# A change to a kernel

A Trainium2 kernel in Tile for eight cores. Each change is traced through the code before it is run; then its result is given, and at the end why.

## The inputs

From the reference program:

~~~python
D_MODEL = 1024
BATCH = 1
SEQ = 1024
DEPTH = 2
N_A_LAYERS = DEPTH // 2
N_B_LAYERS = DEPTH - N_A_LAYERS
INNER_A = 2 * D_MODEL
HEADS_A = 4
HEAD_DIM_A = INNER_A // HEADS_A
QKV_BLOCK = 4
CONV_K = 4
CHUNK = 64
HEAD_DIM_B = 128
HEADS_B = D_MODEL // HEAD_DIM_B
INNER_B = HEADS_B * HEAD_DIM_B
GROUPS_B = ((128, 1), (512, 4), (2048, 16))
N_GROUPS_B = len(GROUPS_B)
BLOCK_B = 128
ALPHA = (2 * DEPTH) ** 0.25
BETA = (8 * DEPTH) ** -0.25
LN_EPS = 1e-5
kernel_name = 'yoco_mlstm_dilated_swa_deepnorm'
_drawn_inputs = setup_float32
def setup_float32(seed: int = 0) -> dict:
    key = jax.random.key(0)
    ks = jax.random.split(key, 20)
    nrm = jax.random.normal
    f32 = jnp.float32
    x = nrm(ks[0], (BATCH, SEQ, D_MODEL), f32)
    ln_g = 1.0 + 0.02 * nrm(ks[1], (DEPTH, D_MODEL), f32)
    ln_b = 0.02 * nrm(ks[2], (DEPTH, D_MODEL), f32)
    a_w_in = nrm(ks[3], (N_A_LAYERS, D_MODEL, 3 * INNER_A), f32) * D_MODEL ** -0.5
    a_conv_w = nrm(ks[4], (N_A_LAYERS, CONV_K, INNER_A), f32) * CONV_K ** -0.5
    a_conv_b = 0.02 * nrm(ks[5], (N_A_LAYERS, INNER_A), f32)
    nblk = INNER_A // QKV_BLOCK
    a_wq = nrm(ks[6], (N_A_LAYERS, nblk, QKV_BLOCK, QKV_BLOCK), f32) * QKV_BLOCK ** -0.5
    a_wk = nrm(ks[7], (N_A_LAYERS, nblk, QKV_BLOCK, QKV_BLOCK), f32) * QKV_BLOCK ** -0.5
    a_wv = nrm(ks[8], (N_A_LAYERS, nblk, QKV_BLOCK, QKV_BLOCK), f32) * QKV_BLOCK ** -0.5
    a_w_if = nrm(ks[9], (N_A_LAYERS, 3 * INNER_A, 2 * HEADS_A), f32) * (3 * INNER_A) ** -0.5
    a_b_if = jnp.concatenate([0.1 * nrm(ks[10], (N_A_LAYERS, HEADS_A), f32),
                              jnp.linspace(3.0, 6.0, HEADS_A, dtype=f32)[None]
                              + 0.1 * nrm(ks[11], (N_A_LAYERS, HEADS_A), f32)], axis=-1)
    a_gn_g = 1.0 + 0.02 * nrm(ks[12], (N_A_LAYERS, INNER_A), f32)
    a_skip = 1.0 + 0.02 * nrm(ks[13], (N_A_LAYERS, INNER_A), f32)
    a_w_out = nrm(ks[14], (N_A_LAYERS, INNER_A, D_MODEL), f32) * INNER_A ** -0.5 * BETA
    b_w_kv = nrm(ks[15], (D_MODEL, 2 * N_GROUPS_B * INNER_B), f32) * D_MODEL ** -0.5
    b_w_in = nrm(ks[16], (N_B_LAYERS, D_MODEL, (N_GROUPS_B + 1) * INNER_B), f32) * D_MODEL ** -0.5
    b_w_out = nrm(ks[17], (N_B_LAYERS, INNER_B, D_MODEL), f32) * INNER_B ** -0.5 * BETA
    return {'x': x, 'ln_g': ln_g, 'ln_b': ln_b, 'a_w_in': a_w_in, 'a_conv_w': a_conv_w, 'a_conv_b': a_conv_b,
            'a_wq': a_wq, 'a_wk': a_wk, 'a_wv': a_wv, 'a_w_if': a_w_if, 'a_b_if': a_b_if, 'a_gn_g': a_gn_g,
            'a_skip': a_skip, 'a_w_out': a_w_out, 'b_w_kv': b_w_kv, 'b_w_in': b_w_in, 'b_w_out': b_w_out}
def setup_float32(seed=0):
    import zlib
    import numpy as np
    out = dict(_drawn_inputs(seed))
    spreads = {}
    factors = {'a_conv_b': 7.979, 'a_gn_g': 8.0, 'a_skip': 8.0}
    for name, (base, spread) in spreads.items():
        noise = np.random.default_rng([zlib.crc32(name.encode()), seed]).standard_normal(out[name].shape)
        drawn = base * np.exp(spread * noise) if base else spread * noise
        out[name] = __import__('jax').numpy.asarray(drawn.astype(out[name].dtype))
    for name, factor in factors.items():
        out[name] = (out[name] * factor).astype(out[name].dtype)
    return out
def setup_inputs():
    return {k: jnp.asarray(v).astype(jnp.bfloat16) for k, v in setup_float32(0).items()}
~~~

## The kernel

This version passes the check below.

~~~python
from contextlib import ExitStack
import numpy as np
import ml_dtypes
from concourse import mybir
import concourse.bass as bass
from concourse.replica_groups import get_hbm_peer
F32 = mybir.dt.float32
BF = mybir.dt.bfloat16
ACT = mybir.ActivationFunctionType
OP = mybir.AluOpType
AX = mybir.AxisListType
ENG = mybir.EngineType
GROUPS = [list(range(8))]
ALPHA = float((2 * 2) ** 0.25)
LN_EPS = 1e-5
NEG = -1e30
DIL = (1, 4, 16)
LNEXP = "natural_log_exp_and_others"
SILU = "silu_and_others"
def input_shard_spec():
    return {}
def _bias_table():
    t = np.zeros((8, 128, 3, 256), np.float32)
    p = np.arange(128)[:, None]
    c = np.arange(256)[None, :]
    for h in range(8):
        slope = 2.0 ** -(h + 1)
        for g, dil in enumerate(DIL):
            if g < 2:
                j = p + 128 - c
                ok = (j >= 0) & (j <= 128)
            else:
                j = 32 + p // 4 - c // 4
                ok = (j >= 0) & (p % 4 == c % 4)
            t[h, :, g] = np.where(ok, -slope * (j * dil), NEG)
    return t.astype(ml_dtypes.bfloat16)
def _perm_tables():
    p = np.arange(128)[:, None]
    q = np.arange(128)[None, :]
    fwd = np.zeros((128, 4, 128), np.float32)
    for c in range(4):
        fwd[:, c] = (q % 4 == c) & (q // 4 == p % 32)
    bwd = fwd.transpose(2, 1, 0).copy()
    tmask = np.zeros((128, 4, 4), np.float32)
    tmask[np.arange(128), :, np.arange(128) // 32] = 1.0
    return np.concatenate([fwd.reshape(128, -1), bwd.reshape(128, -1), tmask.reshape(128, -1)], 1).astype(ml_dtypes.bfloat16)
def _const_table():
    ident = np.eye(128, dtype=np.float32)
    bd = np.zeros((128, 32, 4), np.float32)
    bd[np.arange(128), np.arange(128) // 4] = 1.0
    return np.concatenate([ident, bd.reshape(128, 128)], 1).astype(ml_dtypes.bfloat16)
def _core_table():
    t = np.zeros((8, 128, 265), np.float32)
    row = np.arange(128) % 8
    for c in range(8):
        h = c // 2
        t[c, :, 0:128] = (row == h)[:, None]
        t[c, :, 128:256] = (row == 4 + h)[:, None]
        t[c, :, 256 + (c // 2) * 2:256 + (c // 2) * 2 + 2] = 0.5
        t[c, 8:16, 264] = -1.0
    return t.astype(ml_dtypes.bfloat16)
def kernel(tc, ins, outs):
    nc = tc.nc
    pid = nc.partition_id()
    own = pid * 256
    hb = pid * 128
    x_d = ins["x"][0]
    w_in = ins["a_w_in"][0].rearrange("(k p) (g c) -> p k g c", p=128, g=3)
    bias_tab = nc.inline_tensor(_bias_table(), name="bias_tab")
    perm_tab = nc.inline_tensor(_perm_tables(), name="perm_tab")
    const_tab = nc.inline_tensor(_const_table(), name="const_tab")
    core_tab = nc.inline_tensor(_core_table(), name="core_tab")
    with (
        tc.sbuf_pool(name="per", bufs=1) as per,
        tc.sbuf_pool(name="wk", bufs=2) as wk,
        tc.psum_pool(name="pmm", bufs=4) as pmm,
        tc.psum_pool(name="pac", bufs=2) as pac,
        tc.psum_pool(name="psm", bufs=2) as psm,
        tc.manual_schedule(engines={ENG.PE, ENG.Activation, ENG.SP}),
        ExitStack() as stack,
    ):
        def T(shape, dt, name, tag=None):
            return per.tile(shape, dt, name=name, tag=tag or name)
        early_cm = tc.sbuf_pool(name="early", bufs=1)
        early = early_cm.__enter__()
        def E(shape, dt, name):
            return early.tile(shape, dt, name=name)
        xT = T([128, 2, 8, 512], BF, "xT")
        w_own = E([128, 8, 256], BF, "w_own")
        w_zo = T([128, 8, 2, 256], BF, "w_zo")
        const = T([128, 256], BF, "const")
        core = T([128, 265], BF, "core")
        prow = E([6, 256], BF, "prow")
        lrow = E([32, 128], BF, "lrow")
        wqk = E([128, 2, 3, 4], BF, "wqk")
        wif = E([128, 3, 2, 8], BF, "wif")
        bif = T([16, 1], BF, "bif")
        gng = T([128, 256], BF, "gng")
        wifv = ins["a_w_if"][0].rearrange("(s r) g -> s r g", s=3)
        for i in range(2):
            nc.scalar.dma_start(out=w_own[:, 4 * i:4 * i + 4, :], in_=w_in[:, 4 * i:4 * i + 4, 0, bass.ds(own, 256)])
        nc.gpsimd.dma_start(out=const[:], in_=const_tab[:, :])
        nc.gpsimd.dma_start(out=prow[0:4, :], in_=ins["a_conv_w"][0][:, bass.ds(own, 256)])
        for i, nm in enumerate(("a_conv_b", "a_skip")):
            nc.gpsimd.dma_start(out=prow[4 + i:5 + i, :], in_=ins[nm][0:1, bass.ds(own, 256)])
        for tb in range(2):
            for k in range(8):
                q = nc.scalar if k % 2 else nc.sync
                q.dma_start_transpose(out=xT[:, tb, k, :], in_=x_d[tb * 512:tb * 512 + 512, k * 128:(k + 1) * 128])
        for i, nm in enumerate(("a_wq", "a_wk", "a_wv")):
            nc.gpsimd.dma_start(out=wqk[:, :, i, :], in_=ins[nm][0].rearrange("n i j -> (n i) j")[bass.ds(own, 256), :].rearrange("(c p) j -> p c j", p=128))
        for s in range(3):
            nc.gpsimd.dma_start(out=wif[:, s], in_=wifv[s, bass.ds(own, 256), :].rearrange("(c p) g -> p c g", p=128))
        nc.gpsimd.dma_start(out=core[:], in_=core_tab[bass.ds(pid, 1), :, :].rearrange("o p a -> (o p) a"))
        for d in range(2):
            nc.gpsimd.dma_start(out=bif[8 * d:8 * d + 8, :], in_=ins["a_b_if"][0].rearrange("(g o) -> g o", o=1))
        nc.sync.dma_start(out=w_zo[:, :, 0, :], in_=w_in[:, :, 1, bass.ds(own, 256)])
        nc.sync.dma_start(out=w_zo[:, :, 1, :], in_=w_in[:, :, 2, bass.ds(own, 256)])
        for i, nm in enumerate(("ln_g", "ln_b")):
            nc.sync.dma_start(out=lrow[16 * i:16 * i + 16, :], in_=ins[nm].rearrange("l (c p) -> (l c) p", p=128))
        nc.sync.dma_start(out=gng[:], in_=ins["a_gn_g"][0][bass.ds(own, 256)].partition_broadcast(128))
        xTo = T([128, 2, 8, 64], BF, "xTo")
        for H in range(2):
            nc.sync.dma_start(out=xTo[:, H], in_=xT[:, H, :, bass.ds(pid * 64, 64)])
        wout = [T([128, 16, 1024], BF, "woutA", "wout"), None]
        wB = T([128, 8, 10, 128], BF, "wB")
        bias = T([128, 3, 256], BF, "bias")
        perm = T([128, 1040], BF, "perm")
        queued = []
        def bulk(out, in_):
            d = nc.sync.dma_start(out=out, in_=in_)
            if len(queued) >= 2:
                tc.add_manual_dep(d.ins, queued[-2].ins.name,
                                  mybir.DependencyInfo(mybir.DependencyClass.Sync, mybir.DependencyReason.DATA),
                                  reason="bulk load in flight")
            queued.append(d)
        ident = const[:, 0:128]
        bdm = const[:, 128:256]
        gsel = core[:, 0:256].rearrange("p (a b) -> p a b", a=2)
        pmk = T([128, 8], F32, "pmk")
        nm16 = T([16, 1], F32, "nm16")
        nc.scalar.preload_act_table_set(SILU)
        onesm = T([128, 128], BF, "onesm")
        nc.vector.memset(onesm[:], 1.0)
        onesd = T([128, 128], BF, "onesd")
        nc.vector.memset(onesd[:], 1.0 / 1024)
        zeros = T([128, 512], BF, "zeros")
        nc.vector.memset(zeros[:], 0.0)
        one1 = T([1, 1], F32, "one1")
        nc.vector.memset(one1[:], 1.0)
        epsb = T([128, 1], F32, "epsb")
        nc.vector.memset(epsb[:], LN_EPS)
        xm = E([128, 2, 1032], BF, "xm")
        nc.vector.memset(xm[:, :, 0:8], 0.0)
        xc = E([128, 2, 1024], BF, "xc")
        prm = T([128, 2, 6], F32, "prm")
        lnf = T([128, 2, 2, 8], F32, "lnf")
        pp6 = psm.tile([128, 2, 6], BF, tag="sm", name="pp6")
        for c in range(2):
            nc.tensor.transpose(pp6[:, c, :], prow[:, c * 128:c * 128 + 128], ident[0:6, 0:6])
        nc.vector.tensor_copy(prm[:], pp6[:])
        pxs = [pmm.tile([128, 512], F32, tag="mm", name="pxm%d" % c) for c in range(4)]
        def xm_mm(tb, k):
            for c in range(2):
                nc.tensor.matmul(pxs[2 * tb + c][:], lhsT=w_own[:, k, c * 128:c * 128 + 128],
                                 rhs=xT[:, tb, k, :], start=(k == 0), stop=(k == 7))
        def xm_copy(tb):
            nc.scalar.copy(xm[:, 0, 8 + tb * 512:520 + tb * 512], pxs[2 * tb][:])
            nc.vector.tensor_copy(xm[:, 1, 8 + tb * 512:520 + tb * 512], pxs[2 * tb + 1][:])
        dg = E([128, 2, 4, 128], BF, "dg")
        for c in range(2):
            for kk in range(4):
                nc.vector.tensor_scalar(dg[:, c, kk, :], ident, prm[:, c, kk:kk + 1], None, OP.mult)
        def conv_pe(c, tb):
            a = pac.tile([128, 512], F32, tag="ac", name="cvp")
            for kk in range(4):
                o = 5 + kk + tb * 512
                nc.tensor.matmul(a[:], lhsT=dg[:, c, kk, :], rhs=xm[:, c, o:o + 512], start=(kk == 0), stop=(kk == 3))
            nc.scalar.activation(xc[:, c, tb * 512:(tb + 1) * 512], a[:], ACT.Silu, bias=prm[:, c, 4:5])
        def conv(c, tb):
            a = early.tile([128, 512], F32, tag="cva", name="cva", bufs=2)
            o = 8 + tb * 512
            nc.vector.tensor_scalar(a[:], xm[:, c, o:o + 512], prm[:, c, 3:4], None, OP.mult)
            for kk in range(3):
                s = o - 3 + kk
                nc.vector.scalar_tensor_tensor(a[:], xm[:, c, s:s + 512], prm[:, c, kk:kk + 1], a[:], OP.mult, OP.add)
            return a
        def conv_act(c, tb, a):
            nc.scalar.activation(xc[:, c, tb * 512:(tb + 1) * 512], a[:], ACT.Silu, bias=prm[:, c, 4:5])
        MT = E([128, 2, 3, 128], BF, "MT")
        for c in range(2):
            nc.vector.tensor_tensor(
                MT[:, c].rearrange("p s (n j) -> p s n j", j=4),
                bdm.rearrange("p (o n j) -> p o n j", o=1, j=4).broadcast_to([128, 3, 32, 4]),
                wqk[:, c].rearrange("p s (o j) -> p s o j", o=1).broadcast_to([128, 3, 32, 4]), OP.mult)
        wif16 = E([128, 3, 2, 2, 8], BF, "wif16")
        nc.vector.tensor_copy(wif16[:].rearrange("p s c d g -> p (s c) d g"),
                              wif[:].rearrange("p s c (o g) -> p (s c) o g", o=1).broadcast_to([128, 6, 2, 8]))
        nc.vector.tensor_copy(nm16[:], core[0:16, 264:265])
        nc.vector.tensor_copy(pmk[:], core[:, 256:264])
        bif8 = T([16, 1], F32, "bif8")
        nc.vector.tensor_scalar(bif8[:], bif[:], 0.125, None, OP.mult)
        skd = T([128, 2, 128], BF, "skd")
        for c in range(2):
            nc.vector.tensor_scalar(skd[:, c, :], ident, prm[:, c, 5:6], None, OP.mult)
        for k in range(8):
            xm_mm(0, k)
        xm_copy(0)
        for k in range(4):
            xm_mm(1, k)
        M = E([128, 2, 3, 128], BF, "M")
        for c in range(2):
            pt = psm.tile([128, 3, 128], BF, tag="sm", name="ptM")
            for s in range(3):
                nc.tensor.transpose(pt[:, s, :], MT[:, c, s, :], ident)
            nc.vector.tensor_copy(M[:, c], pt[:])
        for c in range(2):
            conv_pe(c, 0)
        weff = T([128, 2, 2, 16], BF, "weff")
        pw = psm.tile([128, 2, 2, 16], F32, tag="sm", name="pw")
        w16 = lambda s, c: wif16[:, s, c].rearrange("p d g -> p (d g)")
        for c in range(2):
            nc.tensor.matmul(pw[:, c, 0, :], lhsT=MT[:, c, 0, :], rhs=w16(0, c), start=True, stop=False)
            nc.tensor.matmul(pw[:, c, 0, :], lhsT=MT[:, c, 1, :], rhs=w16(1, c), start=False, stop=True)
            nc.tensor.matmul(pw[:, c, 1, :], lhsT=MT[:, c, 2, :], rhs=w16(2, c), start=True, stop=True)
        nc.vector.tensor_copy(weff[:], pw[:])
        for k in range(4, 8):
            xm_mm(1, k)
        th = T([128, 8, 256], BF, "th")
        gz = T([128, 8, 256], BF, "gz")
        sxz = T([128, 8, 256], BF, "sxz")
        def zo_mm(tb):
            pz = pmm.tile([128, 512], F32, tag="mm", name="pz")
            for k in range(8):
                nc.tensor.matmul(pz[:], lhsT=xT[:, tb // 4, k, (tb % 4) * 128:(tb % 4) * 128 + 128],
                                 rhs=w_zo[:, k].rearrange("p a b -> p (a b)"), start=(k == 0), stop=(k == 7))
            return pz
        def zo_act(tb, pz):
            zs = wk.tile([128, 256], BF, tag="zs", name="zs", bufs=4)
            nc.scalar.activation(zs[:], pz[:, 0:256], ACT.Silu)
            nc.scalar.activation(th[:, tb, :], pz[:, 256:512], ACT.Tanh, scale=0.5)
            nc.gpsimd.tensor_tensor(gz[:, tb, :], zs[:], gng[:], OP.mult)
            return zs
        def zo_skip(tb, zs):
            nc.vector.tensor_tensor(sxz[:, tb, :], sxz[:, tb, :], zs[:], OP.mult)
        gsend = E([16, 1024], BF, "gsend")
        gall = [E([128, 512], BF, "gall%d" % H) for H in range(2)]
        qk = T([128, 2, 2, 4, 512], BF, "qk", "qk")
        def gates(tb):
            ts = slice(tb * 512, tb * 512 + 512)
            pg = psm.tile([16, 512], F32, tag="sm", name="pg")
            for c in range(2):
                nc.tensor.matmul(pg[:], lhsT=weff[:, c, 0, :], rhs=xc[:, c, ts], start=(c == 0), stop=False)
                nc.tensor.matmul(pg[:], lhsT=weff[:, c, 1, :], rhs=xm[:, c, 8 + tb * 512:520 + tb * 512], start=False, stop=(c == 1))
            gf = early.tile([16, 512], F32, tag="gf", name="gf")
            nc.vector.tensor_scalar(gf[:], pg[:], bif8[:], None, OP.add)
            gh = early.tile([16, 512], BF, tag="gh", name="gh")
            nc.vector.tensor_copy(gh[:], gf[:])
            nc.vector.scalar_tensor_tensor(gsend[:, ts], gh[:], nm16[:], gf[:], OP.mult, OP.add)
            for c in range(2):
                pq = pmm.tile([128, 512], F32, tag="mm", name="pq")
                nc.tensor.matmul(pq[:], lhsT=M[:, c, 0, :], rhs=xc[:, c, ts], start=True, stop=True)
                nc.scalar.copy(qk[:, tb, 0, c, :], pq[:])
                pk = pmm.tile([128, 512], F32, tag="mm", name="pk")
                nc.tensor.matmul(pk[:], lhsT=M[:, c, 1, :], rhs=xc[:, c, ts], start=True, stop=True)
                nc.scalar.mul(qk[:, tb, 0, 2 + c, :], pk[:], 512.0 ** -0.5)
            with tc.collective(replica_groups=GROUPS, shared_outs=[gall[tb][:], qk[:, tb, 1]], sems=2) as cc:
                r0, r1 = cc.sems
                cc.remote_dma_broadcast_einops(gall[tb][:], gsend[:, ts], remote_sem=r0, repeat="R p f -> S (R p) f")
                cc.wait_inc(r0, 16, acquire=[gall[tb][:]])
                for arm in tc.SwitchCoreId([ENG.Pool], n=128):
                    peer = get_hbm_peer(arm.pa)
                    cc.remote_dma(qk[:, tb, 1], qk[:, tb, 0], remote_sem=r1, pid=peer.peer_pid, routing_id=peer.peer_routing_id,
                                  dma_engine_mask=peer.peer_dma_mask)
                cc.wait_inc(r1, 16, acquire=[qk[:, tb, 1]])
        V = T([128, 8, 264], BF, "V")
        nc.gpsimd.memset(V[:, :, 256:264], 1.0)
        def vskip(tb):
            pv = pmm.tile([128, 512], F32, tag="mm", name="pv")
            for c in range(2):
                nc.tensor.matmul(pv[:, c * 128:c * 128 + 128], lhsT=xm[:, c, 8 + tb * 128:136 + tb * 128], rhs=M[:, c, 2, :], start=True, stop=True)
            for c in range(2):
                nc.tensor.matmul(pv[:, 256 + c * 128:384 + c * 128], lhsT=xc[:, c, tb * 128:tb * 128 + 128], rhs=skd[:, c, :], start=True, stop=True)
            nc.scalar.copy(V[:, tb, 0:256], pv[:, 0:256])
            nc.vector.tensor_copy(sxz[:, tb, :], pv[:, 256:512])
        FM = T([128, 2, 1024], F32, "FM", "FM")
        Fr, Mr = FM[:, 0], FM[:, 1]
        Gcol = T([128, 8], F32, "Gcol")
        enm = T([128, 8], F32, "enm")
        def gaterows(H):
            ts = slice(H * 512, H * 512 + 512)
            pf = pmm.tile([128, 512], F32, tag="mm", name="pf")
            nc.tensor.matmul(pf[:], lhsT=gsel[:, 1, :], rhs=gall[H][:], start=True, stop=True)
            pi = pmm.tile([128, 512], F32, tag="mm", name="pi")
            nc.tensor.matmul(pi[:], lhsT=gsel[:, 0, :], rhs=gall[H][:], start=True, stop=True)
            a = early.tile([128, 512], F32, tag="ga", name="ga", bufs=2)
            nc.scalar.activation(a[:], pf[:], ACT.Abs)
            mf = early.tile([128, 512], F32, tag="gm", name="gm", bufs=2)
            nc.vector.tensor_scalar(mf[:], pf[:], 0.0, None, OP.min)
            nc.scalar.activation(a[:], a[:], ACT.Exp, scale=-1.0)
            nc.scalar.activation(a[:], a[:], ACT.Ln, bias=1.0)
            nc.vector.tensor_tensor_scan(Fr[:, ts], mf[:], a[:], 0.0 if H == 0 else Fr[:, 511:512], OP.add, OP.subtract)
            G = early.tile([128, 512], F32, tag="gg", name="gg", bufs=2)
            nc.vector.tensor_tensor(G[:], pi[:], Fr[:, ts], OP.subtract)
            nc.vector.tensor_tensor_scan(Mr[:, ts], G[:], G[:], 0.0 if H == 0 else Mr[:, 511:512], OP.max, OP.max)
            return G
        def gatecols(H, G):
            pc = psm.tile([128, 8], F32, tag="sm", name="pc")
            for b in range(4):
                nc.tensor.matmul(pc[:, b:b + 1], lhsT=G[0:1, b * 128:b * 128 + 128], rhs=one1[:], start=True, stop=True)
            for b in range(4):
                o = H * 512 + b * 128
                nc.tensor.matmul(pc[:, 4 + b:5 + b], lhsT=Fr[0:1, o:o + 128], rhs=one1[:], start=True, stop=False)
                nc.tensor.matmul(pc[:, 4 + b:5 + b], lhsT=Mr[0:1, o:o + 128], rhs=one1[:], start=False, stop=True)
            nc.vector.tensor_copy(Gcol[:, 4 * H:4 * H + 4], pc[:, 0:4])
            nc.scalar.activation(enm[:, 4 * H:4 * H + 4], pc[:, 4:8], ACT.Exp, scale=-1.0)
        gates(0)
        xm_copy(1)
        cv = [conv(c, 1) for c in range(2)]
        pz0 = zo_mm(0)
        zs = [zo_act(0, pz0)]
        pz1 = zo_mm(1)
        conv_act(0, 1, cv[0])
        zs.append(zo_act(1, pz1))
        conv_act(1, 1, cv[1])
        gates(1)
        nc.scalar.preload_act_table_set(LNEXP)
        G0 = gaterows(0)
        for tb in range(2):
            vskip(tb)
        pz2 = zo_mm(2)
        pz3 = zo_mm(3)
        nc.scalar.preload_act_table_set(SILU)
        zs.append(zo_act(2, pz2))
        zs.append(zo_act(3, pz3))
        for tb in range(2, 4):
            vskip(tb)
        for tb in range(4):
            zo_skip(tb, zs[tb])
        nc.scalar.preload_act_table_set(LNEXP)
        gatecols(0, G0)
        wA = ins["a_w_out"][0].rearrange("(k p) c -> p k c", p=128)
        for i in range(8):
            bulk(wout[0][:, 2 * i:2 * i + 2, :], wA[:, 2 * i:2 * i + 2, :])
        bin_ = ins["b_w_in"][0].rearrange("(k p) (g c) -> p k g c", p=128, g=4)
        bkv = ins["b_w_kv"].rearrange("(k p) (g c) -> p k g c", p=128, g=6)
        srcs = []
        for g in range(3):
            srcs += [(g, bin_[:, :, g, bass.ds(hb, 128)]), (3 + g, bkv[:, :, 2 * g, bass.ds(hb, 128)])]
        srcs += [(9, bin_[:, :, 3, bass.ds(hb, 128)])]
        srcs += [(6 + g, bkv[:, :, 2 * g + 1, bass.ds(hb, 128)]) for g in range(3)]
        for wi, src in srcs[:7]:
            bulk(wB[:, :, wi, :], src)
        bulk(bias[:], bias_tab[bass.ds(pid, 1), :, :, :].rearrange("o p a b -> (o p) a b"))
        bulk(perm[:], perm_tab[:, :])
        for wi, src in srcs[7:]:
            bulk(wB[:, :, wi, :], src)
        SCt = T([128, 12, 512], BF, "SCt", "SC")
        SC = [SCt[:, 0:4], SCt[:, 4:12]]
        uu = [T([128, 4, 256], F32, "uu%d" % H) for H in range(2)]
        def scores(H):
            for sb in range(4 * H + 4):
                t0 = max(sb - 4 * H, 0) * 128
                w = 512 - t0
                tt = slice(H * 512 + t0, H * 512 + 512)
                Wt = wk.tile([128, 512], F32, tag="Wt", name="Wt", bufs=3)
                if sb >= 4 * H:
                    nc.vector.tensor_scalar(Wt[:, :w], Mr[:, tt], Gcol[:, sb:sb + 1], 0.0, OP.subtract, OP.max)
                    nc.scalar.activation(Wt[:, :w], Wt[:, :w], ACT.Exp, scale=-1.0)
                    nc.gpsimd.affine_select(out=Wt[:, :128], in_=Wt[:, :128], pattern=[[1, 128]], compare_op=OP.is_ge,
                                            fill=0.0, base=0, channel_multiplier=-1)
                else:
                    nc.scalar.activation(Wt[:, :w], Mr[:, tt], ACT.Exp, scale=-1.0, bias=Gcol[:, sb:sb + 1])
                psc = pmm.tile([128, 512], F32, tag="mm", name="psc")
                for i, (who, c) in enumerate(((0, 0), (0, 1), (1, 0), (1, 1))):
                    nc.tensor.matmul(psc[:, :w], lhsT=qk[:, sb // 4, who, 2 + c, (sb % 4) * 128:(sb % 4) * 128 + 128],
                                     rhs=qk[:, H, who, c, t0:512], start=(i == 0), stop=(i == 3))
                nc.vector.tensor_tensor(SC[H][:, sb, t0:512], psc[:, :w], Wt[:, :w], OP.mult)
        mvs = [None, None]
        def pv_b(H, b):
            if b == 0:
                mvs[H] = (wk.tile([128, 4, 2], F32, tag="mv", name="mv"), wk.tile([128, 4, 1], F32, tag="den", name="den"))
            mv, den = mvs[H]
            tb = 4 * H + b
            pn = pac.tile([128, 264], F32, tag="ac", name="pn")
            for sb in range(tb + 1):
                nc.tensor.matmul(pn[:, 0:257], lhsT=SC[H][:, sb, b * 128:b * 128 + 128], rhs=V[:, sb, 0:257],
                                 start=(sb == 0), stop=(sb == tb))
            nc.vector.scalar_tensor_tensor(uu[H][:, b, :], th[:, tb, :], 1.0, pn[:, 0:256], OP.add, OP.mult)
            nc.vector.tensor_copy(den[:, b, :], pn[:, 256:257])
            bs = wk.tile([128, 6], F32, tag="bs", name="bs")
            nc.vector.bn_stats(bs[:], uu[H][:, b, :])
            nc.vector.bn_aggr(mv[:, b, :], bs[:])
        def pv_send(H):
            mv, den = mvs[H]
            r2 = wk.tile([128, 4, 1], F32, tag="r2", name="r2")
            nc.vector.scalar_tensor_tensor(den[:], den[:], -1.0, den[:], OP.mult, OP.max)
            nc.vector.tensor_tensor(den[:, :, 0], den[:, :, 0], enm[:, 4 * H:4 * H + 4], OP.max)
            nc.vector.reciprocal(r2[:], den[:])
            nc.vector.tensor_scalar(r2[:], r2[:], 0.5, None, OP.mult)
            sq = wk.tile([128, 4, 1], F32, tag="sq", name="sq")
            snd = T([128, 4, 2], F32, "snd%d" % H)
            nc.vector.tensor_tensor(sq[:], mv[:, :, 0:1], mv[:, :, 0:1], OP.mult)
            nc.vector.tensor_tensor(sq[:], sq[:], mv[:, :, 1:2], OP.add)
            nc.vector.tensor_tensor(sq[:], sq[:], r2[:], OP.mult)
            nc.vector.tensor_tensor(snd[:, :, 1:2], sq[:], r2[:], OP.mult)
            nc.vector.tensor_tensor(snd[:, :, 0:1], mv[:, :, 0:1], r2[:], OP.mult)
            sall = T([128, 8, 8], F32, "sall%d" % H)
            with tc.collective(replica_groups=GROUPS, shared_outs=[sall[:]], sems=1) as cc:
                (recv,) = cc.sems
                cc.remote_dma_broadcast_einops(sall[:], snd[:].rearrange("p a b -> p (a b)"), remote_sem=recv, repeat="R p f -> S p R f")
                cc.wait_inc(recv, 16, acquire=[sall[:]])
            return r2, sall
        def gnorm(H, r2, sall):
            sm = wk.tile([128, 8, 8], F32, tag="sms", name="sms")
            nc.vector.tensor_tensor(sm[:], sall[:], pmk[:].rearrange("p (r o) -> p r o", o=1).broadcast_to([128, 8, 8]), OP.mult)
            ss = wk.tile([128, 4, 2], F32, tag="ss", name="ss")
            nc.vector.tensor_reduce(ss[:].rearrange("p a b -> p (a b)"), sm[:].rearrange("p r x -> p x r"), AX.X, OP.add)
            va = wk.tile([128, 4, 1], F32, tag="va", name="va")
            nc.vector.tensor_tensor(va[:], ss[:, :, 0:1], ss[:, :, 0:1], OP.mult)
            nc.vector.tensor_tensor(va[:], ss[:, :, 1:2], va[:], OP.subtract)
            nc.vector.tensor_scalar(va[:], va[:], 0.0, None, OP.max)
            nc.scalar.activation(va[:], va[:], ACT.Ln, bias=epsb[:])
            nc.scalar.activation(va[:], va[:], ACT.Exp, scale=-0.5)
            ac = wk.tile([128, 4, 2], F32, tag="acf", name="acf")
            nc.vector.tensor_tensor(ac[:, :, 0:1], va[:], r2[:], OP.mult)
            nc.vector.tensor_tensor(ac[:, :, 1:2], ss[:, :, 0:1], va[:], OP.mult)
            nc.vector.tensor_scalar(ac[:, :, 1:2], ac[:, :, 1:2], -1.0, None, OP.mult)
            yT = L([128, 2, 512], BF, "yT%d" % H)
            pt = psm.tile([128, 2, 4, 128], BF, tag="sm", name="pty")
            for b in range(4):
                tb = 4 * H + b
                hn = late.tile([128, 256], BF, tag="hn", name="hn", bufs=4)
                nc.scalar.activation(hn[:], uu[H][:, b, :], ACT.Identity, scale=ac[:, b, 0:1], bias=ac[:, b, 1:2])
                nc.vector.tensor_tensor(hn[:], hn[:], gz[:, tb, :], OP.mult)
                nc.vector.tensor_tensor(hn[:], hn[:], sxz[:, tb, :], OP.add)
                for c in range(2):
                    nc.tensor.transpose(pt[:, c, b, :], hn[:, c * 128:c * 128 + 128], ident)
            nc.scalar.copy(yT[:, 0], pt[:, 0].rearrange("p b t -> p (b t)"))
            nc.vector.tensor_copy(yT[:, 1], pt[:, 1].rearrange("p b t -> p (b t)"))
            ya = L([128, 8, 2, 64], BF, "ya%d" % H)
            with tc.collective(replica_groups=GROUPS, shared_outs=[ya[:]], sems=1) as cc:
                (recv,) = cc.sems
                cc.remote_dma_broadcast_einops(ya[:], yT[:], remote_sem=recv, rearrange="R p k (S f) -> S p R k f")
                cc.wait_inc(recv, 16, acquire=[ya[:]])
            return ya
        def op_mm(layer, yall, nct, res):
            po = pac.tile([128, 8, 64], F32, tag="ac", name="po")
            for oc in range(8):
                for k in range(nct):
                    nc.tensor.matmul(po[:, oc, :], lhsT=wout[layer][:, k, oc * 128:oc * 128 + 128], rhs=yall(k),
                                     start=(k == 0), stop=(k == nct - 1))
            r = late.tile([128, 8, 64], F32, tag="lr", name="lr", bufs=2)
            nc.vector.scalar_tensor_tensor(r[:], res, ALPHA, po[:], OP.mult, OP.add)
            rb = late.tile([128, 2, 8, 64], BF, tag="lrb", name="lrb", bufs=2)
            nc.vector.tensor_copy(rb[:, 0], r[:])
            nc.scalar.activation(rb[:, 1], r[:], ACT.Square)
            return r, rb
        def op_ln(r, rb):
            ps = psm.tile([128, 2, 64], F32, tag="sm", name="ps")
            for i in range(2):
                for oc in range(8):
                    nc.tensor.matmul(ps[:, i, :], lhsT=onesd[:], rhs=rb[:, i, oc, :], start=(oc == 0), stop=(oc == 7))
            st = late.tile([128, 4, 64], F32, tag="lst", name="lst", bufs=2)
            nc.vector.tensor_copy(st[:, 0:2], ps[:])
            nc.vector.tensor_tensor(st[:, 2], st[:, 0], st[:, 0], OP.mult)
            nc.vector.tensor_tensor(st[:, 2], st[:, 1], st[:, 2], OP.subtract)
            nc.vector.tensor_scalar(st[:, 2], st[:, 2], 0.0, None, OP.max)
            nc.scalar.activation(st[:, 3], st[:, 2], ACT.Ln, bias=epsb[:])
            nc.scalar.activation(st[:, 3], st[:, 3], ACT.Exp, scale=-0.5)
            nc.vector.tensor_tensor(r[:], r[:], st[:, 0:1, :].broadcast_to([128, 8, 64]), OP.subtract)
            nc.vector.tensor_tensor(r[:], r[:], st[:, 3:4, :].broadcast_to([128, 8, 64]), OP.mult)
            return r
        def affine(dst, r, layer):
            bc = lambda i: lnf[:, i, layer, :].rearrange("p (c o) -> p c o", o=1).broadcast_to([128, 8, 64])
            nc.vector.tensor_tensor(r[:], r[:], bc(0), OP.mult)
            nc.vector.tensor_tensor(dst, r[:], bc(1), OP.add)
        def x1_send(H, r):
            x1b = x1own[H]
            affine(x1b[:], r, 0)
            with tc.collective(replica_groups=GROUPS, shared_outs=[x1T[:, H]], sems=1) as cc:
                (recv,) = cc.sems
                cc.remote_dma_broadcast_einops(x1T[:, H], x1b[:], remote_sem=recv, repeat="R p k f -> S p k (R f)")
                cc.wait_inc(recv, 16, acquire=[x1T[:, H]])
        x1own = [T([128, 8, 64], BF, "x1own%d" % H) for H in range(2)]
        scores(0)
        G1 = gaterows(1)
        for tb in range(4, 8):
            vskip(tb)
        ptl = psm.tile([128, 32], BF, tag="sm", name="ptl")
        nc.tensor.transpose(ptl[:], lrow[:], ident[0:32, 0:32])
        nc.vector.tensor_copy(lnf[:], ptl[:].rearrange("p (a b c) -> p a b c", a=2, b=2))
        gatecols(1, G1)
        early_cm.__exit__(None, None, None)
        late = stack.enter_context(tc.sbuf_pool(name="late", bufs=1, reuse_waits="tile"))
        def L(shape, dt, name, tag=None):
            return late.tile(shape, dt, name=name, tag=tag or name)
        for b in range(4):
            pv_b(0, b)
        g0 = pv_send(0)
        scores(1)
        pz4 = zo_mm(4)
        ya0 = gnorm(0, *g0)
        nc.scalar.preload_act_table_set(SILU)
        zo_skip(4, zo_act(4, pz4))
        for tb in range(5, 8):
            zo_skip(tb, zo_act(tb, zo_mm(tb)))
        nc.scalar.preload_act_table_set(LNEXP)
        x1T = T([128, 2, 8, 512], BF, "x1T", "xT")
        r0 = op_mm(0, lambda k: ya0[:, k // 2, k % 2, :], 16, xTo[:, 0])
        pv_b(1, 0)
        pv_b(1, 1)
        x1_send(0, op_ln(*r0))
        pv_b(1, 2)
        pv_b(1, 3)
        g1 = pv_send(1)
        qk4 = T([128, 4, 1024], BF, "qk4", "w_zo")
        qk2 = L([128, 2, 1024], BF, "qk2")
        qB = [qk4[:, 0], qk4[:, 1], qk2[:, 0]]
        kB = [qk4[:, 2], qk4[:, 3], qk2[:, 1]]
        vB = [L([128, 2, 4, 128], BF, "vB%d" % g) for g in range(3)]
        zB = L([128, 1024], BF, "zB")
        def qcols(t, g, H, i):
            if g == 0:
                return t[:, H * 512 + i * 128:H * 512 + i * 128 + 128]
            return t[:, H * 512:H * 512 + 512].rearrange("p (u r) -> p r u", r=4)[:, i, :]
        def kcols(t, g, H, i):
            if g == 0:
                s = H * 512 + i * 128
                return t[:, max(s - 128, 0):s + 128], (256 if s else 128)
            return t[:, 0:(H + 1) * 512].rearrange("p (u r) -> p r u", r=4)[:, i, :], 128 * (H + 1)
        fwd = lambda c: perm[:, c * 128:c * 128 + 128]
        bwd = lambda c: perm[:, 512 + c * 128:512 + c * 128 + 128]
        tmask = perm[:, 1024:1040].rearrange("p (c t) -> p c t", c=4)
        outr = outs[0][0].rearrange("(h r p) f -> h p r f", h=2, p=64)
        def proj_qk(H, gs):
            hs = slice(H * 512, H * 512 + 512)
            for g in gs:
                for dst, wi, sc in ((qB[g], g, 128.0 ** -0.5), (kB[g], 3 + g, 1.0)):
                    pp = pmm.tile([128, 512], F32, tag="mm", name="pp")
                    for k in range(8):
                        nc.tensor.matmul(pp[:], lhsT=wB[:, k, wi, :], rhs=x1T[:, H, k, :], start=(k == 0), stop=(k == 7))
                    if wi < 3:
                        nc.scalar.mul(dst[:, hs], pp[:], sc)
                    else:
                        nc.vector.tensor_copy(dst[:, hs], pp[:])
        def scoresB(H):
            Ssb = T([128, 3, 4, 256], F32, "Ssb", "SC")
            mx = wk.tile([128, 3, 4], BF, tag="mx", name="mx")
            for g in range(3):
                for i in range(4):
                    kap, n = kcols(kB[g], g, H, i)
                    ps = pmm.tile([128, 256], F32, tag="mm", name="psB")
                    nc.tensor.matmul(ps[:, :n], lhsT=ident, rhs=bias[:, g, 256 - n:256], start=True, stop=False)
                    nc.tensor.matmul(ps[:, :n], lhsT=qcols(qB[g], g, H, i), rhs=kap, start=False, stop=True)
                    nc.vector.tensor_scalar(Ssb[:, g, i, :n], ps[:, :n], 0.0, -3e38, OP.add, OP.max, accum_out=mx[:, g, i:i + 1])
            m12 = wk.tile([128, 4], BF, tag="m12", name="m12")
            nc.vector.tensor_tensor(m12[:], mx[:, 1, :], mx[:, 2, :], OP.max)
            am = wk.tile([128, 4, 4], BF, tag="am", name="am")
            nc.vector.tensor_tensor(am[:], tmask, m12[:].rearrange("p (c o) -> p c o", o=1).broadcast_to([128, 4, 4]), OP.mult)
            return Ssb, mx, am
        def max1(mx, am):
            pb = psm.tile([128, 4], F32, tag="sm", name="pb")
            for c in range(4):
                nc.tensor.matmul(pb[:], lhsT=fwd(c), rhs=am[:, c, :], start=(c == 0), stop=(c == 3))
            M0 = wk.tile([128, 4], BF, tag="M0", name="M0")
            nc.vector.tensor_tensor(M0[:], mx[:, 0, :], pb[:], OP.max)
            nM = wk.tile([128, 2, 4], F32, tag="nM", name="nM")
            nc.vector.tensor_scalar(nM[:, 0, :], M0[:], -1.0, None, OP.mult)
            return M0, nM
        def max2(M0, nM):
            pb2 = psm.tile([128, 4, 4], F32, tag="sm", name="pb2")
            for c in range(4):
                nc.tensor.matmul(pb2[:, c, :], lhsT=bwd(c), rhs=M0[:], start=True, stop=True)
            t2 = wk.tile([128, 4, 4], F32, tag="t2", name="t2")
            nc.vector.tensor_tensor(t2[:], pb2[:], tmask, OP.mult)
            nc.vector.tensor_reduce(nM[:, 1, :], t2[:], AX.X, OP.add, negate=True)
        def proj_z(H):
            hs = slice(H * 512, H * 512 + 512)
            pp = pmm.tile([128, 512], F32, tag="mm", name="pzB")
            for k in range(8):
                nc.tensor.matmul(pp[:], lhsT=wB[:, k, 9, :], rhs=x1T[:, H, k, :], start=(k == 0), stop=(k == 7))
            nc.vector.tensor_scalar(zB[:, hs], pp[:], -60.0, None, OP.max)
            ez = late.tile([128, 512], F32, tag="ez", name="ez", bufs=2)
            nc.scalar.activation(ez[:], zB[:, hs], ACT.Exp, scale=-1.0)
            return ez
        def proj_v0(H):
            X = x1T[:, H]
            pp = pmm.tile([128, 4, 128], F32, tag="mm", name="pvB")
            for i in range(4):
                for k in range(8):
                    nc.tensor.matmul(pp[:, i, :], lhsT=X[:, k, i * 128:i * 128 + 128], rhs=wB[:, k, 6, :], start=(k == 0), stop=(k == 7))
            nc.vector.tensor_copy(vB[0][:, H], pp[:])
        def proj_v12(H, i2):
            X = x1T[:, H]
            pp = pmm.tile([128, 2, 256], F32, tag="mm", name="pvB2")
            for i in range(2):
                for k in range(8):
                    nc.tensor.matmul(pp[:, i, :], lhsT=qcols(X[:, k, :], 1, 0, 2 * i2 + i), rhs=wB[:, k, 7:9, :].rearrange("p a b -> p (a b)"), start=(k == 0), stop=(k == 7))
            nc.vector.tensor_copy(vB[1][:, H, 2 * i2:2 * i2 + 2], pp[:, :, 0:128])
            nc.scalar.copy(vB[2][:, H, 2 * i2:2 * i2 + 2], pp[:, :, 128:256])
        def exps(H, Ssb, nM):
            P = T([128, 3, 4, 256], BF, "P%d" % H, "FM")
            for g in range(3):
                for i in range(4):
                    _, n = kcols(kB[g], g, H, i)
                    nc.scalar.activation(P[:, g, i, :n], Ssb[:, g, i, :n], ACT.Exp, bias=nM[:, min(g, 1), i:i + 1])
            return P
        def pv(H, P):
            PT = late.tile([128, 3, 4, 2, 128], BF, tag="PT", name="PT")
            for g in range(3):
                pt = psm.tile([128, 4, 2, 128], BF, tag="sm", name="ptP")
                for i in range(4):
                    _, n = kcols(kB[g], g, H, i)
                    for j in range(n // 128):
                        nc.tensor.transpose(pt[:, i, 2 - n // 128 + j, :], P[:, g, i, j * 128:j * 128 + 128], ident)
                lo = 0 if H else 1
                if g == 0 and not H:
                    nc.vector.tensor_copy(PT[:, g, 0, 1, :], pt[:, 0, 1, :])
                    nc.vector.tensor_copy(PT[:, g, 1:4], pt[:, 1:4])
                else:
                    nc.vector.tensor_copy(PT[:, g, :, lo:2, :], pt[:, :, lo:2, :])
            dn = pac.tile([128, 512], F32, tag="ac", name="dn")
            oT = pac.tile([128, 512], F32, tag="ac", name="oT")
            for which, acc in ((0, dn), (1, oT)):
                nc.tensor.matmul(acc[:], lhsT=onesm[:], rhs=zeros[:], start=True, stop=False)
                for g in range(3):
                    for i in range(4):
                        _, n = kcols(kB[g], g, H, i)
                        for j in range(2 - n // 128, 2):
                            if g == 0:
                                kt = H * 4 + i - 1 + j
                                v = vB[0][:, kt // 4, kt % 4, :]
                            else:
                                v = vB[g][:, H - 1 + j, i, :]
                            nc.tensor.matmul(qcols(acc, g, 0, i), lhsT=(v if which else onesm[:]), rhs=PT[:, g, i, j, :],
                                             start=False, stop=(g == 2 and i == 3 and j == 1))
            return dn, oT
        def yout(H, dn, oT, ez):
            hs = slice(H * 512, H * 512 + 512)
            rd = late.tile([128, 512], F32, tag="rd", name="rd", bufs=1)
            nc.vector.scalar_tensor_tensor(rd[:], ez[:], 1.0, dn[:], OP.add, OP.mult)
            nc.scalar.activation(rd[:], rd[:], ACT.Ln)
            nc.scalar.activation(rd[:], rd[:], ACT.Exp, scale=-1.0)
            nc.vector.tensor_tensor(rd[:], rd[:], zB[:, hs], OP.mult)
            yB = L([128, 512], BF, "yB%d" % H, "ya%d" % H)
            nc.vector.tensor_tensor(yB[:], oT[:], rd[:], OP.mult)
            yb = L([128, 8, 64], BF, "yb%d" % H)
            with tc.collective(replica_groups=GROUPS, shared_outs=[yb[:]], sems=1) as cc:
                (recv,) = cc.sems
                cc.remote_dma_broadcast_einops(yb[:], yB[:], remote_sem=recv, rearrange="R p (S f) -> S p R f")
                cc.wait_inc(recv, 16, acquire=[yb[:]])
            return yb
        def final(H, r):
            x2b = L([128, 8, 64], BF, "x2b%d" % H)
            affine(x2b[:], r, 1)
            pt = psm.tile([64, 8, 128], BF, tag="sm", name="pto")
            for oc in range(8):
                nc.tensor.transpose(pt[:, oc, :], x2b[:, oc, :], ident)
            fin = L([64, 1024], BF, "fin%d" % H, "yT%d" % H)
            nc.scalar.copy(fin[:], pt[:].rearrange("p a b -> p (a b)"))
            fall = T([64, 8, 1024], BF, "fall%d" % H, "qk")
            with tc.collective(replica_groups=GROUPS, shared_outs=[fall[:]], sems=1) as cc:
                (recv,) = cc.sems
                cc.remote_dma_broadcast_einops(fall[:], fin[:], remote_sem=recv, repeat="R p f -> S p R f")
                cc.wait_inc(recv, 16, acquire=[fall[:]])
            nc.sync.dma_start(out=outr[H], in_=fall[:])
        proj_qk(0, (0, 1))
        ya1 = gnorm(1, *g1)
        proj_qk(0, (2,))
        r1 = op_mm(0, lambda k: ya1[:, k // 2, k % 2, :], 16, xTo[:, 1])
        wout[1] = T([128, 16, 1024], BF, "woutB", "wout")
        wBo = ins["b_w_out"][0].rearrange("(k p) c -> p k c", p=128)
        for i in range(4):
            bulk(wout[1][:, 2 * i:2 * i + 2, :], wBo[:, 2 * i:2 * i + 2, :])
        ez0 = proj_z(0)
        x1_send(1, op_ln(*r1))
        S0, mx0, am0 = scoresB(0)
        proj_v0(0)
        M00, nM0 = max1(mx0, am0)
        proj_v12(0, 0)
        max2(M00, nM0)
        proj_v12(0, 1)
        P0 = exps(0, S0, nM0)
        proj_qk(1, (0, 1, 2))
        dn0, oT0 = pv(0, P0)
        yb0 = yout(0, dn0, oT0, ez0)
        S1, mx1, am1 = scoresB(1)
        ez1 = proj_z(1)
        M01, nM1 = max1(mx1, am1)
        r0 = op_mm(1, lambda k: yb0[:, k, :], 8, x1own[0][:])
        max2(M01, nM1)
        P1 = exps(1, S1, nM1)
        proj_v0(1)
        proj_v12(1, 0)
        proj_v12(1, 1)
        dn1, oT1 = pv(1, P1)
        yb1 = yout(1, dn1, oT1, ez1)
        final(0, op_ln(*r0))
        final(1, op_ln(*op_mm(1, lambda k: yb1[:, k, :], 8, x1own[1][:])))
~~~

## The check

Each version is built for the chip and then run in the instruction-level simulator with its race detector on. The run must end, and the outputs must be finite and agree with the reference within bounds. A version can fail by a data race, a semaphore race, a deadlock, NaN or inf, wrong values, a read of memory that it has not written, or a refusal by the build. The simulator fills memory that was never written with NaN and refuses most reads of bytes that still belong to an earlier tile. Tile gives a tile its slot at its first write; tiles of one tag take their slots in the order in which the code first writes them, while other ready work may be reordered; a deadlock over slots is found when the kernel is built.

## Change 1, to the kernel above

~~~diff
--- before.py
+++ after.py
@@ -97,32 +97,32 @@
         bif = T([16, 1], BF, "bif")
         gng = T([128, 256], BF, "gng")
         wifv = ins["a_w_if"][0].rearrange("(s r) g -> s r g", s=3)
-        for i in range(2):
-            nc.scalar.dma_start(out=w_own[:, 4 * i:4 * i + 4, :], in_=w_in[:, 4 * i:4 * i + 4, 0, bass.ds(own, 256)])
+        xn = T([128, 8, 1024], BF, "xn", "wout")
+        xv = x_d.rearrange("(a p) d -> p a d", p=128)
+        for i in range(4):
+            nc.sync.dma_start(out=xn[:, 2 * i:2 * i + 2, :], in_=xv[:, 2 * i:2 * i + 2, :])
+            if i == 1:
+                nc.scalar.dma_start(out=w_own[:], in_=w_in[:, :, 0, bass.ds(own, 256)])
+        nc.scalar.dma_start(out=w_zo[:, :, 0, :], in_=w_in[:, :, 1, bass.ds(own, 256)])
+        nc.scalar.dma_start(out=w_zo[:, :, 1, :], in_=w_in[:, :, 2, bass.ds(own, 256)])
         nc.gpsimd.dma_start(out=const[:], in_=const_tab[:, :])
         nc.gpsimd.dma_start(out=prow[0:4, :], in_=ins["a_conv_w"][0][:, bass.ds(own, 256)])
         for i, nm in enumerate(("a_conv_b", "a_skip")):
             nc.gpsimd.dma_start(out=prow[4 + i:5 + i, :], in_=ins[nm][0:1, bass.ds(own, 256)])
-        for tb in range(2):
-            for k in range(8):
-                q = nc.scalar if k % 2 else nc.sync
-                q.dma_start_transpose(out=xT[:, tb, k, :], in_=x_d[tb * 512:tb * 512 + 512, k * 128:(k + 1) * 128])
         for i, nm in enumerate(("a_wq", "a_wk", "a_wv")):
             nc.gpsimd.dma_start(out=wqk[:, :, i, :], in_=ins[nm][0].rearrange("n i j -> (n i) j")[bass.ds(own, 256), :].rearrange("(c p) j -> p c j", p=128))
+        nc.gpsimd.dma_start(out=core[:], in_=core_tab[bass.ds(pid, 1), :, :].rearrange("o p a -> (o p) a"))
         for s in range(3):
-            nc.gpsimd.dma_start(out=wif[:, s], in_=wifv[s, bass.ds(own, 256), :].rearrange("(c p) g -> p c g", p=128))
-        nc.gpsimd.dma_start(out=core[:], in_=core_tab[bass.ds(pid, 1), :, :].rearrange("o p a -> (o p) a"))
+            nc.sync.dma_start(out=wif[:, s], in_=wifv[s, bass.ds(own, 256), :].rearrange("(c p) g -> p c g", p=128))
         for d in range(2):
-            nc.gpsimd.dma_start(out=bif[8 * d:8 * d + 8, :], in_=ins["a_b_if"][0].rearrange("(g o) -> g o", o=1))
-        nc.sync.dma_start(out=w_zo[:, :, 0, :], in_=w_in[:, :, 1, bass.ds(own, 256)])
-        nc.sync.dma_start(out=w_zo[:, :, 1, :], in_=w_in[:, :, 2, bass.ds(own, 256)])
+            nc.sync.dma_start(out=bif[8 * d:8 * d + 8, :], in_=ins["a_b_if"][0].rearrange("(g o) -> g o", o=1))
         for i, nm in enumerate(("ln_g", "ln_b")):
             nc.sync.dma_start(out=lrow[16 * i:16 * i + 16, :], in_=ins[nm].rearrange("l (c p) -> (l c) p", p=128))
         nc.sync.dma_start(out=gng[:], in_=ins["a_gn_g"][0][bass.ds(own, 256)].partition_broadcast(128))
         xTo = T([128, 2, 8, 64], BF, "xTo")
         for H in range(2):
             nc.sync.dma_start(out=xTo[:, H], in_=xT[:, H, :, bass.ds(pid * 64, 64)])
-        wout = [T([128, 16, 1024], BF, "woutA", "wout"), None]
+        wout = [None, None]
         wB = T([128, 8, 10, 128], BF, "wB")
         bias = T([128, 3, 256], BF, "bias")
         perm = T([128, 1040], BF, "perm")
@@ -160,6 +160,13 @@
             nc.tensor.transpose(pp6[:, c, :], prow[:, c * 128:c * 128 + 128], ident[0:6, 0:6])
         nc.vector.tensor_copy(prm[:], pp6[:])
         pxs = [pmm.tile([128, 512], F32, tag="mm", name="pxm%d" % c) for c in range(4)]
+        def x_tr(t):
+            pt = psm.tile([128, 8, 128], BF, tag="sm", name="ptx")
+            for k in range(8):
+                nc.tensor.transpose(pt[:, k, :], xn[:, t, k * 128:k * 128 + 128], ident)
+            o = (t % 4) * 128
+            nc.vector.tensor_copy(xT[:, t // 4, 0:4, o:o + 128], pt[:, 0:4])
+            nc.scalar.copy(xT[:, t // 4, 4:8, o:o + 128], pt[:, 4:8])
         def xm_mm(tb, k):
             for c in range(2):
                 nc.tensor.matmul(pxs[2 * tb + c][:], lhsT=w_own[:, k, c * 128:c * 128 + 128],
@@ -203,11 +210,13 @@
         skd = T([128, 2, 128], BF, "skd")
         for c in range(2):
             nc.vector.tensor_scalar(skd[:, c, :], ident, prm[:, c, 5:6], None, OP.mult)
+        for t in range(4):
+            x_tr(t)
         for k in range(8):
             xm_mm(0, k)
         xm_copy(0)
-        for k in range(4):
-            xm_mm(1, k)
+        for t in range(4, 6):
+            x_tr(t)
         M = E([128, 2, 3, 128], BF, "M")
         for c in range(2):
             pt = psm.tile([128, 3, 128], BF, tag="sm", name="ptM")
@@ -224,7 +233,9 @@
             nc.tensor.matmul(pw[:, c, 0, :], lhsT=MT[:, c, 1, :], rhs=w16(1, c), start=False, stop=True)
             nc.tensor.matmul(pw[:, c, 1, :], lhsT=MT[:, c, 2, :], rhs=w16(2, c), start=True, stop=True)
         nc.vector.tensor_copy(weff[:], pw[:])
-        for k in range(4, 8):
+        for t in range(6, 8):
+            x_tr(t)
+        for k in range(8):
             xm_mm(1, k)
         th = T([128, 8, 256], BF, "th")
         gz = T([128, 8, 256], BF, "gz")
@@ -339,6 +350,7 @@
             zo_skip(tb, zs[tb])
         nc.scalar.preload_act_table_set(LNEXP)
         gatecols(0, G0)
+        wout[0] = T([128, 16, 1024], BF, "woutA", "wout")
         wA = ins["a_w_out"][0].rearrange("(k p) c -> p k c", p=128)
         for i in range(8):
             bulk(wout[0][:, 2 * i:2 * i + 2, :], wA[:, 2 * i:2 * i + 2, :])
~~~

### Trace

1. Hunks in the diff's order.
 - Loads: `w_own` goes from two DMAs to one on the ACT queue. New tile `xn` [128, 8, 1024] BF on tag "wout" is filled by four SP DMAs. Both `w_zo` loads move to the ACT queue, and `wif` and `bif` move to SP. `core` moves earlier on the Pool queue. The sixteen `dma_start_transpose` calls into `xT` are removed.
 - `wout = [None, None]`: woutA is no longer created there.
 - New function `x_tr(t)`: eight PE transposes into a `psm` tile "ptx" (tag "sm"), then a DVE copy and an ACT copy into `xT`.
 - Calls: `x_tr(0..3)` before `xm_mm(0, k)`, `x_tr(4..5)` after `xm_copy(0)`, `x_tr(6..7)` before `xm_mm(1, 0..7)`.
 - woutA is created after `gatecols(0, G0)`.

2. `xn` contents. `xv` is `x_d.rearrange("(a p) d -> p a d", p=128)`, so `xn[p, a, d]` holds row a*128+p. Trip i=0 fills a=0,1, i=1 fills 2,3 and i=3 fills 6,7. All eight blocks are written before any `x_tr`. Per partition it takes 8*1024*2 = 16384 bytes, against 32768 for woutA on the same tag, so the slot size does not grow.

3. Does `x_tr` lay out `xT` as the removed loads did? The old load gave `xT[p, tb, k, s]` = x[tb*512+s, k*128+p]. For t=0, k=0 the transpose of `xn[:, 0, 0:128]` gives pt[p, 0, q] = x[q, p], stored at o=0 of tb 0. For t=5, o=128 and tb=1, which is rows 640..767, and 512+128 is 640. For t=7, o=384 and the rows are 896..1023. The halves 0:4 and 4:8 together cover all eight k. The values agree with the old layout.

4. Is "ptx" legal? Its size is 8*128*2 = 2048 bytes per partition, exactly one bank. The input is BF and the output BF, as the Trainium skill's PSUM page requires for a transpose, which writes the input dtype. Runs are 128 elements with unit step, so each pair of 2-byte elements fills an aligned word. The eight transposes overwrite disjoint columns and nothing accumulates, so clearing the bank's written-bits is harmless. DVE and ACT both read the bank, and Tile serializes two engines on one bank of a tensor. DVE and ACT may read BF from PSUM.

5. Can tag "sm" (2 slots) lock up? First-write order is pp6, ptx0 to ptx3, ptx4, ptx5, ptM twice, pw, ptx6, ptx7, and so on. ptx1 needs pp6 and ptx0 to occupy the two slots. ptx2 needs ptx0's two copies, which need only the transposes and earlier ACT and DVE work. ptx6 needs an earlier ptM copied to `M`, which DVE does once MT exists. `pw` needs `w16` and `MT`, whose writers precede it. ACT's program order is the copies of ptx0..3, `xm_copy(0)`'s half, the copies of ptx4 and ptx5, the Silu from `conv_pe`, then ptx6 and ptx7. Each waits only for PE work already earlier in PE order. No cycle appears.

6. `xm_mm` on PE. Groups pxm0 and pxm1 use k 0..7, then pxm2 and pxm3 use k 0..7 in one loop instead of two. Each tile has its own bank in `pmm` (4 slots), `start` falls at k=0 and `stop` at k=7. The counts are the same 8 trips as before.

7. Tag "wout" has one slot: xn, then woutA, then woutB. woutA's first write is the first `bulk` after `gatecols(0, G0)`. xn's last reader is the transposes of `x_tr(7)`, issued on PE well before. SP waits there for xn's release, and no PE or ACT instruction needed for that release waits for a later SP load. `op_mm` reads `wout[layer]` when called, after the assignment, so `None` is not met.

8. Moved loads. `w_own`, `w_zo`, `wif`, `bif` and `core` are all written before their first readers in program order, and each gets the same bytes. The waits that leave with the removed block are the ones on the transposing DMAs. Those also provided the writer of `xT`, so every reader of `xT` needs a look.

9. Readers of `xT`: `xm_mm` (after `x_tr`), `zo_mm` (after all `x_tr`), and one more, left as unchanged context in the second part of the load hunk:
 `for H in range(2): nc.sync.dma_start(out=xTo[:, H], in_=xT[:, H, :, bass.ds(pid * 64, 64)])`.
 This stands directly after the `gng` load, far above `x_tr(0)`. Formerly the sixteen transposes stood above it. Who now writes `xT` before it? `xT = T(...)` only creates the tile, no memset touches it, and the first writers are the two copies in `x_tr`, traced later.

10. Could Tile order the DMA after those copies? Tile tracks dependences from the access history in the order traced. At the DMA the history of `xT` holds no write, so no read-after-write edge exists. The later copies get a write-after-read edge to this DMA, which forces the opposite order: the copies wait for the DMA. SP is also under `manual_schedule`, so its DMA keeps its place in the queue.

11. Trip H=0 reads `xT[:, 0, :, pid*64 : +64]`, and H=1 the same columns of half 1, 8*64 elements per partition each. None of these bytes has been written by the kernel. `xT` is also the first tile of tag "xT" (x1T comes much later), so no earlier tile has lent it data. A slot is given at first write, and this access precedes that write. The read is thus of memory that was never written, on every core and schedule.

12. What would follow if the read were let through? `xTo[:, 0]` and `xTo[:, 1]` feed `op_mm(0, ..., xTo[:, 0])` and `xTo[:, 1]` as the residual in `scalar_tensor_tensor(r[:], res, ALPHA, po[:], ...)`. The fill of unwritten memory is NaN, so NaN would reach r, x1 and the output. That is the downstream sign of the same fault, met later.

13. Weighing. Layout, banks, slots, tag "wout" and the moved loads all close. The `xTo` DMAs read `xT` before any writer in the traced order, a certain fault on all schedules, and the earliest one. The forecast is a failure as a read of never-written memory; a build refusal over the missing slot or NaN from the same read are the less likely forms.

Verdict before the run: it reads memory that it has not written, or goes out of bounds (chance of passing: 3 in 100).

### Result

The version read memory that it had not written, or went out of bounds.

~~~text
concourse.bass_interp.WorkerFailure: Worker process crashed during simulation: 1 (exit code 1), 2 (exit code 1), 3 (exit code 1), 4 (exit code 1), 5 (exit code 1), 6 (exit code 1), 7 (exit code 1), 8 (exit code 1)
Worker 1 raised RuntimeError: Attempt to read data for sbuf tensor xT_121 (id: 6) accessed memory that's uninitialized
(The other workers' errors are in this exception's `raised`, and on stderr.)
~~~

## Trying a fix

Steps 9 to 11 found this fault: the uninitialized `xT_121` in worker 1's message is `xT`, read by the two `xTo` DMAs left above every `x_tr`. A repair must trace both after the writers; directly after `x_tr(7)` both halves are complete and `op_mm` is later.

~~~diff
--- before.py
+++ after.py
@@ -121,6 +121,4 @@
         nc.sync.dma_start(out=gng[:], in_=ins["a_gn_g"][0][bass.ds(own, 256)].partition_broadcast(128))
         xTo = T([128, 2, 8, 64], BF, "xTo")
-        for H in range(2):
-            nc.sync.dma_start(out=xTo[:, H], in_=xT[:, H, :, bass.ds(pid * 64, 64)])
         wout = [None, None]
         wB = T([128, 8, 10, 128], BF, "wB")
@@ -236,4 +234,6 @@
         for t in range(6, 8):
             x_tr(t)
+        for H in range(2):
+            nc.sync.dma_start(out=xTo[:, H], in_=xT[:, H, :, bass.ds(pid * 64, 64)])
         for k in range(8):
             xm_mm(1, k)
~~~

Each `xTo` DMA now follows both copies of all eight `x_tr` calls, so it waits for initialized bytes. No tile is added. SP waits there for PE, DVE and ACT, but all loads those copies need precede it in SP order, and the `wout` bulks come later, so no cycle appears. `x1T` still takes tag "xT" after these reads. The remaining risk is a second fault in the new transposes or in the slot shared by `xn` and `woutA`, which the early stop hid. Chance of passing: 89 in 100.

The patched version passed the check.

The pass confirms that the two `xTo` reads now come after their writers, and that no second fault shows in the simulator; the patched version was not run on a chip. The patch cures the fault and keeps the whole change. Trip H=0 could also stand after `x_tr(3)`. The forecast's "all loads those copies need precede it in SP order" is false: `const`, which holds `ident`, is loaded on the Pool queue.

## Why change 1 failed

The deciding rule is Tile's: dependences follow the access history in traced order, so a read traced before a tile's first write has no writer to wait for. Before the change, the sixteen `dma_start_transpose` calls into `xT` stood above these lines and gave each `xTo` DMA its read-after-write dependence.

A chip would be harmed: `xTo` would hold stale SBUF bytes, which `op_mm` multiplies by `ALPHA` as the residual (not run).

The trace in hindsight. Step 9 found the orphaned reader, and steps 10 and 11 decided the case. The run settles the doubt in step 13 between this form, a build refusal and NaN: the build went through and the read itself was refused. At least two sentences of step 5 are wrong, though its conclusion holds. `ptx1` is the third tile of tag "sm", so it needs `pp6` to be released by the copy into `prm`, not `pp6` and `ptx0` to occupy the slots. The ACT work does not wait for PE alone: the Silu in `conv_pe` also needs `prm` from DVE, and Tile serializes the DVE and ACT copies that read one bank of "ptx". These waits point at work traced earlier, so there is still no cycle. The patched version keeps `x_tr`, the "ptx" tiles and the shared "wout" slot, so its pass agrees with steps 3 and 7 and with the conclusion of step 5 in the simulator.

To carry over. When a change replaces the writers of a tile by ones that stand later in the code, list every reader of that tile, unchanged context lines included, and check that each is still traced after the new writers.
